# A change to a kernel

A Trainium2 kernel in raw Bass. Each change is traced through the code before it is run; then its result is given, and at the end why.

## The inputs

From the reference program:

~~~python
D_MODEL = 1024
BATCH = 1
SEQ = 512
DEPTH = 1
D_A = D_MODEL
K_A = 3
D_B = D_MODEL
K_B = 31
N_MEM = 256
N_HEADS = 4
HEAD_DIM = D_MODEL // N_HEADS
D_ATT = N_HEADS * HEAD_DIM
N_BRANCH = 3
D_FF = 2816
K_F = 3
EPS = 1e-6
IN_SPLITS = (3 * D_A, 3 * D_A + 2 * D_B, 3 * D_A + 2 * D_B + D_ATT)
D_IN = 3 * D_A + 2 * D_B + D_ATT + N_BRANCH * D_MODEL
N_MIXERS = 4
NEG = -1e30
BIG = 1e30
T5_BUCKETS = 32
T5_MAX_DIST = 128
ATTN_HEADS = 16
HEAD_DIM_2 = D_MODEL // ATTN_HEADS
KV_HEADS = 4
GQA = ATTN_HEADS // KV_HEADS
Q_BLOCK = 128
SWA_WINDOW = 128
RWKV_HEAD = 64
RWKV_HEADS = D_MODEL // RWKV_HEAD
RWKV_LORA_W = 64
RWKV_LORA_A = 64
RWKV_GN_EPS = 64e-5
NSA_CMP_LEN = 32
NSA_CMP_STRIDE = 16
NSA_CMP_HIDDEN = 128
NSA_SEL_LEN = 64
NSA_TOPK = 16
NSA_WINDOW = 512
NSA_SEL_QCHUNK = 64
LRU_WIDTH = 1280
LRU_BLOCKS = 16
LRU_BLOCK = LRU_WIDTH // LRU_BLOCKS
LRU_C = 8.0
CONV_WIDTH = 4
_drawn_inputs = setup_inputs
def setup_inputs(seed=0):
    out = dict(first_inputs(seed))
    for name, value in second_inputs(seed + 1).items():
        if name != "x":
            out[name + "_2"] = value
    return out
def setup_inputs(seed=0):
    import zlib
    import numpy as np
    out = dict(_drawn_inputs(seed))
    spreads = {}
    factors = {'norm_mix_g': 2.859,
     'norm_mem_g': 8.0,
     'b_gate': 8.0,
     'conv_b_bias': 4.177,
     'ln_b_g': 7.733,
     'ln_b_b': 8.0,
     'norm_ffn_g': 4.333,
     'norm_final_g': 2.913,
     'norm_g_2': 5.023,
     'a_sinks_2': 33.825}
    for name, (base, spread) in spreads.items():
        noise = np.random.default_rng([zlib.crc32(name.encode()), seed]).standard_normal(out[name].shape)
        drawn = base * np.exp(spread * noise) if base else spread * noise
        out[name] = __import__('jax').numpy.asarray(drawn.astype(out[name].dtype))
    for name, factor in factors.items():
        out[name] = (out[name] * factor).astype(out[name].dtype)
    return out
~~~

## The kernel

This version passes the check below. Parts that the changes do not touch are left out, as marked.

~~~python
from contextlib import ExitStack
import concourse.bass as bass
from concourse import mybir
F32 = mybir.dt.float32
F32R = mybir.dt.float32r
ALU = mybir.AluOpType
ACT = mybir.ActivationFunctionType
AX_X = mybir.AxisListType.X
P = 128
SEQ = 512
D = 1024
KT = D // P
MEM = 256
# ... lines 14 to 19 left out
UNIT = KT * P
SLOTS = 4
R_KV = 0
R_LONG = 4
# ... lines 24 to 30 left out
R_DOWN = 41
R_QKV = 47
R_Z = 50
R_LAST = 52
# ... lines 35 to 46 stand in the diff
CONV_Q = 4
CONV_SHORT = (6, 0, 2, 6, 0, 3)
CONV_A = (6, 5)
CONV_ENDS = 3
# ... lines 51 to 57 left out
_at = 0
for _name, _n in (("g_mix", KT), ("g_mem", KT), ("long_w", KT * TAPS), ("long_b", KT), ("ln_g", KT), ("ln_b", KT),
                  ("gate_b", 3 * KT), ("short_w", 3 * KT), ("g_ffn", KT), ("ffn_w", 3 * 2 * F_TILES),
                  ("g_final", KT), ("g_second", KT), ("g_last", KT), ("sinks", HEADS_B)):
# ... lines 62 to 68 stand in the diff
        top = [0]
        def sb(name, shape, dt, kb=None):
            n = 4
            for v in shape[1:]:
                n *= v
            if kb is None:
                at = TEMPS + top[0]
                top[0] += (n + 31) // 32 * 32
            else:
                at = int(kb * 1024)
            return nc.alloc_sbuf_tensor_at(name, shape, dt, offset=base + at)
        TEMPS = 185 * 1024
        def sem(name):
            return ctx.enter_context(nc.semaphore(name))
        raw = [sb(f"w_raw{s}", [P, UNIT], F32, 4 * s) for s in range(SLOTS)]
        w_high = sb("w_high", [P, SLOTS, UNIT], F32R, 16)
        w_low = sb("w_low", [P, SLOTS, UNIT], F32R, 32)
        h_high = sb("h_high", [P, KT, SEQ], F32R, 48)
        h_low = sb("h_low", [P, KT, SEQ], F32R, 64)
        long_u = sb("long_u", [P, KT, SEQ + 1], F32, 80)
        x_in = sb("x_in", [P, KT, SEQ], F32, 97)
# ... lines 90 to 92 left out
        mem_high = sb("mem_high", [P, KT, MEM], F32R, 113)
        mem_low = sb("mem_low", [P, KT, MEM], F32R, 121)
# ... lines 95 to 99 left out
        mem_in = sb("mem_in", [P, KT, MEM], F32, 161)
        k_mem = sb("k_mem", [P, KT, MEM], F32, 161)
        v_mem = sb("v_mem", [P, 2, D], F32, 169)
        v_high = sb("v_high", [P, 2, D], F32R, 161)
        v_low = sb("v_low", [P, 2, D], F32R, 169)
        k_high = ya_low[:, :, 0:MEM]
        k_low = ya_low[:, :, MEM:2 * MEM]
# ... lines 107 to 112 stand in the diff
        xg_high = sb("xg_high", [P, KT, SEQ], F32R, 145)
        xg_low = sb("xg_low", [P, KT, SEQ], F32R, 161)
        rstd_ffn = sb("rstd_ffn", [P, SEQ], F32, 177)
# ... lines 116 to 145 left out
        square = sb("square", [P, 2, SEQ], F32)
        sum_sq = sb("sum_sq", [P, SEQ], F32)
        stat_col = sb("stat_col", [P, 8], F32)
        root_col = sb("root_col", [P, 8], F32)
# ... lines 150 to 166 left out
        x_sum = part[:, 0, :]
        rstd_mem = gate[:, 0, 0:MEM]
        rstd2 = square[:, 0, :]
        probs_low = sb("probs_low", [P, 2, SEQ], F32R, square_at + 2)
        ones, ident = ones_sb[:, :], ident_sb[:, :]
        def col(name, j):
            return par[:, bass.ds(j + PARAMS[name], 1)]
        acc = ctx.enter_context(nc.psum_tensor("acc", [P, SLOTS, SEQ], F32))
        side = ctx.enter_context(nc.psum_tensor("side", [P, 4, SEQ], F32))
        strip_dram = nc.dram_tensor("strip_dram", [HEADS_B, 3 * P], F32, kind="Internal")
        rows_dram = nc.dram_tensor("rows_dram", [P, HEADS_B * 3 * P], F32, kind="Internal")
        landed = [sem(f"weights_landed{s}") for s in range(SLOTS)]
        first_landed = [sem(f"first_landed{c}") for c in range(CHUNKS)]
        chunk_high = sem("chunk_high")
        chunk_low = sem("chunk_low")
        weight_high = sem("weight_high")
# ... lines 183 to 191 stand in the diff
        squared = sem("squared")
        square_added = sem("square_added")
        sum_cleared = sem("sum_cleared")
        stat_done = sem("stat_done")
        stat_read = sem("stat_read")
        recip_done = sem("recip_done")
        root_done = sem("root_done")
        rstd_ready = sem("rstd_ready")
        scaled = sem("scaled")
        act_high = sem("act_high")
        act_low = sem("act_low")
# ... lines 203 to 253 left out
        rstd_mem_kept = sem("rstd_mem_kept")
# ... lines 255 to 295 left out
        def at_least(eng, s, n):
            if not isinstance(n, int) or n > 0:
                eng.wait_ge(s, n)
# ... lines 299 to 302 left out
        def take_window(act, it):
            p, n = it // 4, it % 4
            act.wait_ge(sw_pv, it + 1)
            act.activation(o2[:, 4 * p:4 * p + 4, n * P:(n + 1) * P],
                           acc[:, 2, :].rearrange("p (r c) -> p r c", r=4), ACT.Copy).then_inc(sw_out, 1)
        block = ctx.enter_context(nc.Block())
        @block.sync
# ... lines 310 to 316 stand in the diff
                sp.dma_start(raw[s][:, :], weights[s]).then_inc(landed[s], 16)
            def load(m, s):
# ... lines 319 to 336 stand in the diff
                sp.wait_ge(result_ready, t + 1)
                sp.dma_start(out[t * P:(t + 1) * P, 0:SEQ], result[:, t, 0:SEQ]).then_inc(stored, 16)
# ... lines 339 to 353 stand in the diff
            pool.dma_start(table_sb, table).then_inc(tables_landed, 16)
            pool.dma_start(onehot_sb, onehot[0:32, :]).then_inc(tables_landed, 16)
            pool.dma_start(neg_sb, onehot[32:48, :]).then_inc(tables_landed, 16)
# ... lines 357 to 363 left out
            pool.wait_ge(unit_done, 4 * R_QKV)
# ... lines 365 to 371 left out
        def _(act):
            def round_high(m, s):
                if isinstance(m, int) and m >= ROUNDS:
                    return
                act.wait_ge(landed[s], 16 * m + (16 if s >= 2 else 0))
                at_least(act, unit_done, 4 * m + (s - 3))
                act.activation(w_high[:, s, :], raw[s][:, :], ACT.Copy).then_inc(weight_high, 1)
            def ahead(m, s):
                round_high(m + (s + 2) // 4, (s + 2) % 4)
            def squares(norm, k, src, width, *waits):
                n = KT * norm + k
                for w in waits:
                    act.wait_ge(*w)
                at_least(act, square_added, n - 1)
# ... lines 386 to 392 stand in the diff
                    act.wait_ge(scaled, first - KT + k + 1)
                    act.activation(high[:, k, :], part[:, k % 2, 0:width], ACT.Copy).then_inc(act_high, 1)
            def gate_of(m, half, bias_col=None):
                act.wait_ge(unit_done, 4 * m + (2 * half + 1))
                at_least(act, taken[2 * half + 1], m)
                act.activation(gate[:, half, :], acc[:, 2 * half, :], ACT.Sigmoid,
                               bias=0.0 if bias_col is None else bias_col).then_inc(taken[2 * half], 1)
# ... lines 400 to 408 stand in the diff
                    at = c * CHUNK
                    act.activation(w_high[:, s, at:at + CHUNK], raw[s][:, at:at + CHUNK], ACT.Copy)\
                       .then_inc(chunk_high if c < CHUNKS - 1 else weight_high, 1)
                if c == 0:
                    act.wait_ge(par_landed, 16)
                act.wait_ge(mem_landed[c], 16)
# ... lines 415 to 448 stand in the diff
                for s in range(SLOTS):
                    ahead(m, s)
                    if s % 2 == 1:
                        gate_of(m, s // 2)
                        j = 2 * m + (s // 2 - 2 * R_LONG)
                        act.activation(k_high[:, j, :], k_mem[:, j, :], ACT.Copy).then_inc(key_high, 1)
            act.wait_ge(key_low, KT)
            for b in range(2):
                act.activation(v_high[:, b, :], v_mem[:, b, :], ACT.Copy).then_inc(value_high, 1)
            with act.Fori(R_Q, R_SHORT) as m:
                for s in range(SLOTS):
                    ahead(m, s)
                    act.wait_ge(unit_done, 4 * m + (s + 1))
                    act.activation(q_high[:, 4 * m + (s - 4 * R_Q), :], acc[:, s, :], ACT.Copy,
                                   scale=1.0 / 16).then_inc(query_high, 1)
# ... lines 464 to 514 left out
            def ln_work(m, s):
# ... lines 516 to 521 left out
                for k in LN_TILES.get(i, ()):
                    act.wait_ge(ln_scaled, k + 1)
                    act.activation(part[:, k % 2, :], part[:, k % 2, :], ACT.Silu, bias=col("ln_b", k),
                                   scale=col("ln_g", k)).then_inc(ln_silu, 1)
# ... lines 526 to 670 left out
        def _(pe):
            def product(m, s, moving, width=SEQ, blocks=range(KT), bank=None, first=True, last=True,
                        used=None, ready=None, skip=0, ends=True):
                bank = s if bank is None else bank
                pe.wait_ge(weight_low, 4 * m + (s + 1))
                if first:
                    at_least(pe, taken[bank], uses(m, bank) if used is None else used)
                for b, k in enumerate(blocks):
                    if ready:
                        pe.wait_ge(ready[0], ready[1] + k + 1)
                    for w, v in ((w_high, 0), (w_high, 1), (w_low, 0)):
                        mm = pe.matmul(acc[:, bank, 0:width], w[:, s, (skip + b) * P:(skip + b + 1) * P],
                                       moving[v][:, k, :], start=first and b == 0 and w is w_high and v == 0,
                                       stop=last and b == len(blocks) - 1 and w is w_low)
                if ends:
                    mm.then_inc(unit_done, 1)
            def two(m, s, moving, ready, width=SEQ, between={}):
# ... lines 688 to 690 left out
                for k in range(KT):
# ... lines 692 to 694 left out
                    for i in range(2):
                        for w, v in ((w_high, 0), (w_high, 1), (w_low, 0)):
                            mm = pe.matmul(acc[:, s + i, 0:width], w[:, s + i, k * P:(k + 1) * P],
                                           moving[v][:, k, :], start=k == 0 and w is w_high and v == 0,
                                           stop=k == KT - 1 and w is w_low)
                        if k == KT - 1:
                            mm.then_inc(unit_done, 1)
            def rows(m, s, still, tiles, of=None):
                pe.wait_ge(weight_low, 4 * m + (s + 2))
                for i in range(2):
                    at_least(pe, taken[s + i], uses(m, s + i))
                half = tiles // 2
                for t in range(tiles) if of is None else of:
                    at = 2 * P * (t % half)
                    for k in range(KT):
                        for v, w in ((0, w_high), (0, w_low), (1, w_high)):
                            mm = pe.matmul(acc[:, s + t // half, at:at + 2 * P], still[v][:, k, t * P:(t + 1) * P],
                                           w[:, s:s + 2, k * P:(k + 1) * P], start=k == 0 and v == 0 and w is w_high,
                                           stop=k == KT - 1 and v == 1)
# ... lines 714 to 720 stand in the diff
                    mm = pe.matmul(side[:, bank, t:t + 1], sums[:, t * P:(t + 1) * P], ones[:, 0:1],
# ... lines 722 to 728 stand in the diff
                                   start=True, stop=True)
# ... lines 730 to 735 stand in the diff
                    pe.wait_ge(chunk_low, 2 * c + 2)
# ... lines 737 to 770 stand in the diff
            with pe.Fori(R_LONG + 1, R_SHORT) as m:
                for s in range(SLOTS):
                    product(m, s, h)
            def attend(head, stage):
                if stage == 0:
                    for s in range(SLOTS):
                        pe.wait_ge(taken[s], R_SHORT)
                    at_least(pe, o_low_done, 2 * head)
                    pe.wait_ge(key_low, KT)
                    for t in range(4):
                        for d in range(2):
                            for query, key in ((q_high, k_high), (q_high, k_low), (q_low, k_high)):
                                mm = pe.matmul(side[:, t // 2, MEM * (t % 2):MEM * (t % 2) + MEM],
# ... lines 784 to 786 left out
                    mm.then_inc(scores_done, 1)
                if stage == 3:
                    pe.wait_ge(probs_ready, 4 * head + 4)
                    at_least(pe, turned_low, 2 * head)
                    for t in range(4):
                        for b in range(2):
                            mm = pe.transpose(side[:, 2 + b, t * P:(t + 1) * P], probs[:, t, b * P:(b + 1) * P],
                                              ident)
                    mm.then_inc(probs_turned, 1)
                if stage == 5:
                    pe.wait_ge(value_low, 2)
                    pe.wait_ge(turned_low, 2 * head + 2)
                    for d in range(2):
                        for b in range(2):
                            for i, (v, p) in enumerate(((v_high, probs_high[:, b, :]), (v_high, probs_low[:, b, :]),
                                                        (v_low, probs_high[:, b, :]))):
                                mm = pe.matmul(side[:, d, :], v[:, b, (2 * head + d) * P:(2 * head + d + 1) * P],
# ... lines 804 to 916 left out
            def outputs(it):
# ... lines 918 to 922 left out
                for half in range(2):
                    for b in blocks:
                        for e in range(2):
                            at, g = 64 * e, 2 * p + e
                            mm = pe.matmul(acc[at:at + 64, 2, MEM * half:MEM * (half + 1)],
# ... lines 928 to 950 left out
            def last(k, t, half):
                s, bank = k % 4, (acc if t < 2 else side)[:, 2 * (t % 2) + half, :]
                for o, w in ((o2_high, w_high), (o2_high, w_low), (o2_low, w_high)):
                    mm = pe.matmul(bank, o[:, k, t * P:(t + 1) * P], w[:, s, half * SEQ:(half + 1) * SEQ],
# ... lines 955 to 957 left out
            for k in range(LAST_BY_TILE):
                pe.wait_ge(weight_low, 4 * R_LAST + k + 1)
                pe.wait_ge(gated_low, k + 1)
                for t in (2, 3, 0, 1):
# ... lines 962 to 964 left out
                    if k == 0 and t == 1:
                        pe.wait_ge(sw_out, KT)
                        pe.wait_ge(taken[Z_BANK], uses(R_Z, 0) + KT)
                    for half in range(2):
                        mm = last(k, t, half)
                mm.then_inc(unit_done, 1)
            pe.wait_ge(weight_low, 4 * R_LAST + KT)
            pe.wait_ge(gated_low, KT)
            for t in range(4):
                for half in range(2):
                    for k in range(LAST_BY_TILE, KT):
                        mm = last(k, t, half)
                    mm.then_inc(last_done, 1)
        @block.vector
        def _(dve):
            def take_low(m, s):
                if isinstance(m, int) and m >= ROUNDS:
                    return
                dve.wait_ge(weight_high, 4 * m + (s + 1))
                dve.tensor_tensor(w_low[:, s, :], raw[s][:, :], w_high[:, s, :].bitcast(F32), ALU.subtract)\
                   .then_inc(weight_low, 1)
            def ahead(m, s):
                take_low(m + (s + 2) // 4, (s + 2) % 4)
            def clear_sum(n):
                dve.memset(sum_sq[:, :], 0.0).then_inc(sum_cleared, 1)
            def add_square(norm, k, slot, width=SEQ):
# ... lines 991 to 1008 stand in the diff
                                         ALU.mult, ALU.mult).then_inc(scaled, 1)
            def low_tile(first, k, high, low, width):
                dve.wait_ge(act_high, first + k + 1)
# ... lines 1012 to 1018 stand in the diff
                    if k:
                        low_tile(first, k - 1, high, low, width)
                low_tile(first, KT - 1, high, low, width)
            taps = list(range(1, TAPS)) + [0]
            def conv(tile, ops):
                for n in ops:
                    if n == TAPS:
                        dve.wait_ge(conv_step, 32 * tile + n)
                        dve.tensor_tensor(conv_sum, conv_sum, long_u[:, tile, 1:SEQ + 1], ALU.add)\
# ... lines 1028 to 1031 left out
                    if n == 0:
                        dve.wait_ge(taken[1 + 2 * (tile % 2)], R_LONG + tile // 2 + 1)
                        at_least(dve, conv_step, 32 * tile)
                        dve.tensor_scalar(conv_acc, long_u[:, tile, 0:SEQ], w, col("long_b", tile),
                                          ALU.mult, ALU.add).then_inc(conv_step, 1)
                    elif shift:
                        dve.wait_ge(conv_step, 32 * tile + n)
                        dve.scalar_tensor_tensor(conv_acc[:, shift:SEQ], long_u[:, tile, 1:SEQ + 1 - shift], w,
                                                 conv_acc[:, shift:SEQ], ALU.mult, ALU.add).then_inc(conv_step, 1)
                    else:
                        dve.wait_ge(conv_step, 32 * tile + n)
                        dve.scalar_tensor_tensor(long_u[:, tile, 1:SEQ + 1], long_u[:, tile, 1:SEQ + 1], w,
                                                 conv_acc, ALU.mult, ALU.add).then_inc(conv_step, 1)
            for c in range(CHUNKS):
                for s in range(2):
                    at = c * CHUNK
                    if c < CHUNKS - 1:
# ... lines 1049 to 1051 left out
                    dve.tensor_tensor(w_low[:, s, at:at + CHUNK], raw[s][:, at:at + CHUNK],
                                      w_high[:, s, at:at + CHUNK].bitcast(F32), ALU.subtract)\
                       .then_inc(chunk_low if c < CHUNKS - 1 else weight_low, 1)
                dve.wait_ge(par_landed, 16)
                for k in range(2 * c, 2 * c + 2):
                    dve.wait_ge(act_high, k + 1)
# ... lines 1058 to 1104 stand in the diff
                    conv(at[0] // steps, [at[0] % steps])
                    at[0] += 1
            for m in range(R_LONG, R_Q):
                for s in range(SLOTS):
                    ahead(m, s)
                    if m > R_LONG:
                        conv_by(CONV_LONG[s % 2])
                    if s % 2 == 1:
                        half = s // 2
                        dve.wait_ge(taken[s - 1], m + 1)
                        dve.wait_ge(unit_done, 4 * m + (s + 1))
                        dve.tensor_tensor(long_u[:, 2 * (m - R_LONG) + half, 1:SEQ + 1], acc[:, s, :],
                                          gate[:, half, :], ALU.mult).then_inc(taken[s], 1)
                        j = 2 * (m - R_LONG) + half
# ... lines 1119 to 1196 left out
            def mix_round(m, first, kind, extra=None):
                for s in range(SLOTS):
                    ahead(m, s)
                    if s % 2 == 1:
# ... lines 1201 to 1207 left out
                        else:
# ... lines 1209 to 1214 left out
                            dve.memset(small[:, 5, 0:1], 0.0).then_inc(taken[s], 1)
# ... lines 1216 to 1221 left out
            def ln_work(m, s):
# ... lines 1223 to 1226 left out
                if i == LN_MEAN:
                    dve.wait_ge(mean_done, 1)
                    dve.tensor_scalar(mean, side[:, 2, :], 1.0 / D, None, ALU.mult).then_inc(mean_read, 1)
                    dve.wait_ge(mean_read, 1)
                if i in LN_CENTRE:
                    for k in LN_CENTRE[i]:
                        dve.tensor_tensor(long_u[:, k, 1:SEQ + 1], long_u[:, k, 1:SEQ + 1], mean,
                                          ALU.subtract).then_inc(centred, 1)
                    for k in LN_CENTRE[i]:
                        add_square(N_LN, k, k % 2)
# ... lines 1237 to 1243 stand in the diff
                       .then_inc(ln_scaled, 1)
                for k in LN_TILES.get(i, ()):
                    dve.wait_ge(ln_high, k + 1)
# ... lines 1247 to 1256 left out
            with dve.Fori(R_MIX_B, R_OUT) as m:
                mix_round(m, R_MIX_B, 2, merge_low)
            dve.wait_ge(x_again, 16)
            def residual_round(m, first, norm, dst, src, gained=False):
                for s in range(SLOTS):
                    ahead(m, s)
                    n = 4 * m + (s - 4 * first)
                    dve.wait_ge(unit_done, 4 * m + (s + 1))
                    dve.tensor_tensor(dst[:, n, :], acc[:, s, :], src[:, n, :], ALU.add).then_inc(taken[s], 1)
                    add_square(norm, n, s % 2)
                    if gained:
                        dve.wait_ge(gained_high, n + 1)
                        dve.scalar_tensor_tensor(xg_low[:, n, :], dst[:, n, :], col("g_ffn", n),
                                                 xg_high[:, n, :].bitcast(F32), ALU.mult, ALU.subtract)\
                           .then_inc(gained_low, 1)
            with dve.Fori(R_OUT, R_UP) as m:
                residual_round(m, R_OUT, N_FFN, x1, x1, True)
# ... lines 1274 to 1280 stand in the diff
                if opening:
                    dve.wait_ge(rstd_ffn_kept, 1)
                    for s in range(2):
                        ahead(m, s + 2)
                        dve.wait_ge(unit_done, 4 * m + s + 1)
                        dve.tensor_tensor(square[:, s, :], acc[:, s, :], rstd_ffn[:, :], ALU.mult)\
                           .then_inc(first_scaled, 1)
                        dve.wait_ge(first_scaled, s + 1)
                        dve.memset(small[:, 5, 0:1], 0.0).then_inc(taken[s], 1)
                for s in range(SLOTS):
                    if not opening and not (second and s == 0):
                        ahead(m, s)
                    first_pair = opening and s < 2
                    u = square[:, s, :] if first_pair else acc[:, s, :]
# ... lines 1295 to 1299 left out
                    dve.scalar_tensor_tensor(y[:, 1:SEQ], u[:, 0:SEQ - 1], col("ffn_w", w + 1), y[:, 1:SEQ],
                                             ALU.mult, ALU.add).then_inc(ffn_step, 1)
# ... lines 1302 to 1321 left out
            def down_body(i):
                for e in range(12):
                    m, s, n = 3 * i + (R_DOWN + e // 4), e % 4, 4 * i + e // 3
                    ahead(m, s)
                    if e % 3 == 2:
# ... lines 1327 to 1335 left out
                        dve.scalar_tensor_tensor(xn_low[:, n, :], x2[:, n, :], gain2[:, n:n + 1],
                                                 xn_high[:, n, :].bitcast(F32), ALU.mult, ALU.subtract)\
                           .then_inc(act_low, 1)
# ... lines 1339 to 1343 left out
            dve.tensor_tensor(gain2[:, :], g_final, g_second, ALU.mult).then_inc(gain2_done, 1)
            down_body(0)
            dve.wait_ge(strip_done, 1)
            dve.tensor_tensor(strip, side[0:HEADS_B, 2, 0:3 * P], neg_sb, ALU.add).then_inc(strip_ready, 1)
            down_body(1)
            def root_times(k):
                dve.wait_ge(unit_done, 4 * R_QKV + k + 1)
                dst, scale = (q2[:, k, :], 1.0 / 8) if k < KT else (k2[:, k - KT, :], 1.0)
                dve.scalar_tensor_tensor(dst, acc[:, k % 4, :], scale, rstd2, ALU.mult, ALU.mult)\
# ... lines 1353 to 1362 stand in the diff
            dve.wait_ge(second_step, 1)
            dve.reciprocal(stat_col[:, 4:8], stat_col[:, 4:8]).then_inc(second_step, 1)
            dve.reciprocal(stat_col[:, 0:4], stat_col[:, 0:4]).then_inc(recip_done, 1)
            clear_sum(N_FINAL + 1)
            for m in range(R_QKV, R_Z):
                for s in range(SLOTS):
                    k = 4 * (m - R_QKV) + s
                    if k > 1:
                        ahead(m, s)
                    if k == 2:
                        dve.wait_ge(rstd2_ready, 1)
                        dve.tensor_copy(rstd2, side[:, 2, :]).then_inc(rstd2_kept, 1)
# ... lines 1375 to 1381 stand in the diff
                    if 4 <= k:
                        n = k - 4
                        dve.wait_ge(y_turned, n + 1)
                        t, at = n // 2, SEQ * (n % 2)
                        dve.scalar_tensor_tensor(y_rows[:, t, at:at + SEQ], side[:, n % 2, :], root_col[:, t:t + 1],
                                                 g_final_rows[:, at:at + SEQ], ALU.mult, ALU.mult)\
                           .then_inc(y_ready, 1)
            dve.wait_ge(bias_landed, 16)
            def biased(step):
# ... lines 1391 to 1394 left out
                at_least(dve, sw_turned, step - 2)
                for r in range(4):
                    at, head = MEM * (r % 2), 4 * (2 * p + r // 2) + 2 * half + r % 2
# ... lines 1398 to 1556 left out
~~~

## The check

Each version is built for the chip and then run in the instruction-level simulator with its race detector on. The run must end, and the outputs must be finite and agree with the reference within bounds. A version can fail by a data race, a semaphore race, a deadlock, NaN or inf, wrong values, a read of memory that it has not written, or a refusal by the build. The simulator fills memory that was never written with NaN and refuses most reads of bytes that still belong to an earlier tile.

## Change 1, to the kernel above

~~~diff
--- before.py
+++ after.py
@@ -35,12 +35,6 @@
 ROUNDS = 54
 DOWN_SKIPS = 4
 LAST_BY_TILE = 5
-X_TILES = {12: (0, 1), 13: (2, 3), 14: (4, 5), 15: (6, 7)}
-X_SQUARES = {4: (0, 1), 5: (2, 3), 9: (6, 7)}
-X_SQUARES_EARLY = {8: (4, 5)}
-X_ROOT = 10
-K_TILES = {4: (0, 1, 2, 3), 5: (4,), 6: (5,), 7: (6,)}
-K_TILES_EARLY = {8: (7,)}
 CHUNKS = 4
 CHUNK = UNIT // CHUNKS
 CONV_LONG = (5, 4)
@@ -62,7 +56,7 @@
     PARAMS[_name] = _at
     _at += _n
 N_PARAMS = _at
-N_MEM, N_X, N_LN, N_FFN, N_FINAL, N_LAST = range(6)
+N_MEM, N_X, N_LN, N_FFN, N_FINAL, N_LAST = range(-2, 4)
 def build(nc, weights, x, mem, params, consts, table, onehot, rows_g, out):
     with ExitStack() as ctx:
         base = 16512
@@ -107,6 +101,8 @@
         merged = sb("merged", [P, KT, SEQ], F32, 161)
         m_high = sb("m_high", [P, KT, SEQ], F32R, 97)
         m_low = sb("m_low", [P, KT, SEQ], F32R, 113)
+        mem_sq = sb("mem_sq", [P, CHUNKS, 2 * MEM], F32, 48)
+        x_sq = sb("x_sq", [P, KT, SEQ], F32, 64)
         x1 = sb("x1", [P, KT, SEQ], F32, 80)
         f_high = sb("f_high", [P, F_TILES, SEQ], F32R, 97)
         f_low = sb("f_low", [P, F_TILES, SEQ], F32R, 141)
@@ -183,9 +179,13 @@
         weight_low = sem("weight_low")
         unit_done = sem("unit_done")
         taken = [sem(f"result_taken{s}") for s in range(SLOTS)]
-        x_landed = [sem(f"x_landed{i}") for i in range(2)]
+        x_landed = [sem(f"x_landed{i}") for i in range(4)]
         x_again = sem("x_again")
         mem_landed = [sem(f"mem_landed{i}") for i in range(CHUNKS)]
+        mem_squared = sem("mem_squared")
+        mem_added = sem("mem_added")
+        x_squared = sem("x_squared")
+        x_added = sem("x_added")
         par_landed = sem("par_landed")
         consts_landed = sem("consts_landed")
         pads_set = sem("pads_set")
@@ -310,7 +310,6 @@
         def _(sp):
             for c in range(CHUNKS):
                 at = c * CHUNK
-                sp.dma_start(mem_in[:, 2 * c:2 * c + 2, :], mem[:, 2 * c:2 * c + 2, :]).then_inc(mem_landed[c], 16)
                 for s in range(2):
                     sp.dma_start(raw[s][:, at:at + CHUNK], weights[s, :, at:at + CHUNK]).then_inc(first_landed[c], 16)
             for s in range(2, SLOTS):
@@ -319,18 +318,16 @@
                 sp.wait_ge(weight_low, 4 * m + (s - 3))
                 sp.dma_start(raw[s][:, :], weights[4 * m + s]).then_inc(landed[s], 16)
             def load_x(i):
-                sp.dma_start(x_in[:, 4 * i:4 * i + 4, :], x[:, 4 * i:4 * i + 4, :]).then_inc(x_landed[i], 16)
+                sp.dma_start(x_in[:, 2 * i:2 * i + 2, :], x[:, 2 * i:2 * i + 2, :]).then_inc(x_landed[i], 16)
+            load_x(0)
+            load_x(1)
             load(1, 0)
             load(1, 1)
-            load_x(0)
+            load_x(2)
             load(1, 2)
             load(1, 3)
-            load(2, 0)
-            load(2, 1)
-            load_x(1)
-            load(2, 2)
-            load(2, 3)
-            with sp.Fori(3, ROUNDS) as m:
+            load_x(3)
+            with sp.Fori(2, ROUNDS) as m:
                 for s in range(SLOTS):
                     load(m, s)
             for t in range(4):
@@ -339,15 +336,15 @@
             sp.wait_ge(stored, 16 * 8)
         @block.gpsimd
         def _(pool):
+            pool.dma_start(ones, consts[:, 0:P]).then_inc(consts_landed, 16)
+            pool.dma_start(ident, consts[:, P:2 * P]).then_inc(consts_landed, 16)
             pool.memset(long_u[:, :, 0:1], 0.0).then_inc(pads_set, 1)
             pool.memset(conv_sum, 0.0).then_inc(pads_set, 1)
-            pool.memset(x_sum, 0.0).then_inc(pads_set, 1)
-            pool.wait_ge(pads_set, 3)
-            for k in range(KT):
-                pool.wait_ge(squared, KT * N_X + k + 1)
-                pool.wait_ge(square_added, KT * N_X + k)
-                pool.tensor_tensor(x_sum, x_sum, square[:, k % 2, :], ALU.add)\
-                    .then_inc(square_added, 1)
+            for k in range(1, KT):
+                pool.wait_ge(x_squared, k + 1)
+                at_least(pool, x_added, k - 1)
+                pool.tensor_tensor(x_sum, x_sum if k > 1 else x_sq[:, 0, :], x_sq[:, k, :], ALU.add)\
+                    .then_inc(x_added, 1)
             pool.wait_ge(ln_low, KT)
             pool.dma_start(x1[:, :, :], x).then_inc(x_again, 16)
             pool.wait_ge(ffn_low, F_TILES)
@@ -386,7 +383,7 @@
                 act.activation(square[:, k % 2, 0:width], src, ACT.Square).then_inc(squared, 1)
             def root(norm, n=SEQ // P):
                 cols, _ = stats(norm, n)
-                act.wait_ge(recip_done, norm + 1)
+                act.wait_ge(recip_done, norm + 3)
                 act.activation(root_col[:, cols], stat_col[:, cols], ACT.Sqrt).then_inc(root_done, 1)
             def high_tiles(first, high, width):
                 for k in range(KT):
@@ -400,9 +397,12 @@
             def x_high(k):
                 act.wait_ge(scaled, k + 1)
                 act.activation(h_high[:, k, :], part[:, k % 2, :], ACT.Copy).then_inc(act_high, 1)
+            def load_memory(c):
+                act.dma_start(mem_in[:, 2 * c:2 * c + 2, :], mem[:, 2 * c:2 * c + 2, :]).then_inc(mem_landed[c], 16)
+            load_memory(0)
             act.dma_start(par[:, :], params).then_inc(par_landed, 16)
-            act.dma_start(ones, consts[:, 0:P]).then_inc(consts_landed, 16)
-            act.dma_start(ident, consts[:, P:2 * P]).then_inc(consts_landed, 16)
+            for c in range(1, CHUNKS):
+                load_memory(c)
             for c in range(CHUNKS):
                 act.wait_ge(first_landed[c], 32)
                 for s in range(2):
@@ -415,34 +415,52 @@
                 for k in range(2 * c, 2 * c + 2):
                     act.activation(mem_high[:, k, :], mem_in[:, k, :], ACT.Copy, scale=col("g_mem", k))\
                        .then_inc(act_high, 1)
-            def mem_squares(j):
-                if j == 3:
-                    act.wait_ge(square_added, 2)
-                act.activation((sum_sq if j == 0 else square[:, j % 2, :]).rearrange("p (a b) -> p a b", a=2),
-                               mem_in[:, 2 * j:2 * j + 2, :], ACT.Square).then_inc(squared, 2)
+            def unit_high(*units):
+                for i in units:
+                    round_high(i // 4, i % 4)
+            def mem_squares(c):
+                act.activation(mem_sq[:, c, :].rearrange("p (a b) -> p a b", a=2), mem_in[:, 2 * c:2 * c + 2, :],
+                               ACT.Square).then_inc(mem_squared, 1)
+            def x_squares(i):
+                act.wait_ge(x_landed[i], 16)
+                for k in (2 * i, 2 * i + 1):
+                    act.activation(x_sq[:, k, :], x_in[:, k, :], ACT.Square).then_inc(x_squared, 1)
+            def take_values(v):
+                act.wait_ge(unit_done, 2 * SLOTS + 2 * v + 2)
+                for t in range(2):
+                    src = side[:, v, 2 * P * t:2 * P * (t + 1)] if v < 2 else acc[:, 2 * (v - 2) + t, 0:2 * P]
+                    act.activation(v_mem[:, t, 2 * P * v:2 * P * (v + 1)], src, ACT.Copy,
+                                   scale=root_col[:, 4 + t:5 + t]).then_inc(taken[2 * (v % 2) + t], 1)
+            unit_high(2)
             mem_squares(0)
             mem_squares(1)
-            for m in range(R_KV, R_LONG):
-                for s in range(SLOTS):
-                    for k in X_SQUARES_EARLY.get(4 * m + s, ()):
-                        squares(N_X, k, x_in[:, k, :], SEQ, (x_landed[k // 4], 16))
-                    ahead(m, s)
-                    if m == 0 and s < 2:
-                        mem_squares(2 + s)
-                    if m == 0 and s == 2:
-                        root(N_MEM, MEM // P)
-                    for k in X_SQUARES.get(4 * m + s, ()):
-                        squares(N_X, k, x_in[:, k, :], SEQ, (x_landed[k // 4], 16))
-                    if 4 * m + s == X_ROOT:
-                        root(N_X)
-                    for k in X_TILES.get(4 * m + s, ()):
-                        x_high(k)
-                    if m >= 2 and s % 2 == 1:
-                        act.wait_ge(unit_done, 4 * m + s + 1)
-                        at = 4 * P * (m - 2) + 2 * P * (s // 2)
-                        for t in range(2):
-                            act.activation(v_mem[:, t, at:at + 2 * P], acc[:, s - 1 + t, 0:2 * P], ACT.Copy,
-                                           scale=root_col[:, 4 + t:5 + t]).then_inc(taken[s - 1 + t], 1)
+            unit_high(3)
+            mem_squares(2)
+            mem_squares(3)
+            x_squares(0)
+            unit_high(4, 5)
+            x_squares(1)
+            unit_high(6)
+            x_squares(2)
+            unit_high(7)
+            x_squares(3)
+            unit_high(8)
+            root(N_MEM, MEM // P)
+            unit_high(9, 10, 11)
+            root(N_X)
+            for k in range(2):
+                x_high(k)
+            take_values(0)
+            unit_high(12, 13)
+            for k in range(2, 5):
+                x_high(k)
+            take_values(1)
+            unit_high(14, 15)
+            for k in range(5, KT):
+                x_high(k)
+            take_values(2)
+            unit_high(16, 17)
+            take_values(3)
             for s in range(SLOTS):
                 act.wait_ge(taken[s], 2)
             with act.Fori(R_LONG, R_Q) as m:
@@ -714,7 +732,12 @@
                 if t == tiles - 1:
                     mm.then_inc(unit_done, 2)
             def total(norm, width):
-                pe.wait_ge(square_added, KT * (norm + 1))
+                if norm == N_MEM:
+                    pe.wait_ge(mem_added, CHUNKS)
+                elif norm == N_X:
+                    pe.wait_ge(x_added, KT - 1)
+                else:
+                    pe.wait_ge(square_added, KT * (norm + 1))
                 bank = stats(norm, 1)[1]
                 sums = x_sum if norm == N_X else sum_sq
                 for t in range(width // P):
@@ -722,7 +745,7 @@
                                    start=True, stop=True)
                 mm.then_inc(stat_done, 1)
             def spread(norm, width):
-                pe.wait_ge(root_done, norm + 1)
+                pe.wait_ge(root_done, norm + 3)
                 cols, bank = stats(norm, width // P)
                 for t in range(width // P):
                     mm = pe.matmul(side[:, bank, t * P:(t + 1) * P], root_col[:, cols][:, t:t + 1].broadcast_to((P, P)), ident,
@@ -730,6 +753,30 @@
                 mm.then_inc(rstd_ready, 1)
             h = (h_high, h_low)
             memory = (mem_high, mem_low)
+            def key_part(i, k):
+                s, at = i % 4, MEM * (i // 4)
+                for w, v in ((w_high, 0), (w_high, 1), (w_low, 0)):
+                    mm = pe.matmul(acc[:, s, at:at + MEM], w[:, s, k * P:(k + 1) * P], memory[v][:, k, :],
+                                   start=k == 0 and w is w_high and v == 0, stop=k == KT - 1 and w is w_low)
+                if k == KT - 1:
+                    mm.then_inc(unit_done, 1)
+            def key_unit(i):
+                pe.wait_ge(weight_low, i + 1)
+                for k in range(KT):
+                    key_part(i, k)
+            def value_rows(v, t):
+                m, s = R_KV + 2 + v // 2, 2 * (v % 2)
+                pe.wait_ge(weight_low, 4 * m + s + 2)
+                if v >= 2:
+                    pe.wait_ge(taken[s + t], m)
+                dst = side[:, v, 2 * P * t:2 * P * (t + 1)] if v < 2 else acc[:, s + t, 0:2 * P]
+                for k in range(KT):
+                    for o, w in ((mem_high, w_high), (mem_high, w_low), (mem_low, w_high)):
+                        mm = pe.matmul(dst, o[:, k, t * P:(t + 1) * P], w[:, s:s + 2, k * P:(k + 1) * P],
+                                       start=k == 0 and o is mem_high and w is w_high,
+                                       stop=k == KT - 1 and o is mem_low)
+                if t == 1:
+                    mm.then_inc(unit_done, 2)
             for k in range(KT):
                 c = k // 2
                 if k % 2 == 0 and c < CHUNKS - 1:
@@ -737,34 +784,22 @@
                 if k == 2 * CHUNKS - 2:
                     pe.wait_ge(weight_low, 2)
                 pe.wait_ge(act_low, k + 1)
-                for s in range(2):
-                    for w, v in ((w_high, 0), (w_high, 1), (w_low, 0)):
-                        mm = pe.matmul(acc[:, s, 0:MEM], w[:, s, k * P:(k + 1) * P], memory[v][:, k, :],
-                                       start=k == 0 and w is w_high and v == 0, stop=k == KT - 1 and w is w_low)
-                    if k == KT - 1:
-                        mm.then_inc(unit_done, 1)
+                for i in range(2):
+                    key_part(i, k)
+            for i in range(2, 6):
+                key_unit(i)
             pe.wait_ge(consts_landed, 32)
-            for i in range(2, SLOTS):
-                product(0, i, memory, MEM)
             total(N_MEM, MEM)
-            for s in range(2):
-                pe.wait_ge(weight_low, 4 + s + 1)
-                for k in range(KT):
-                    for w, v in ((w_high, 0), (w_high, 1), (w_low, 0)):
-                        mm = pe.matmul(side[:, s, 0:MEM], w[:, s, k * P:(k + 1) * P], memory[v][:, k, :],
-                                       start=k == 0 and w is w_high and v == 0, stop=k == KT - 1 and w is w_low)
-                mm.then_inc(unit_done, 1)
-                if s == 0:
-                    spread(N_MEM, MEM)
-            for s in range(2, SLOTS):
-                product(1, s, memory, MEM)
-            rows(R_KV + 2, 0, memory, 2)
-            rows(R_KV + 2, 2, memory, 2, range(1))
+            key_unit(6)
+            spread(N_MEM, MEM)
+            key_unit(7)
             total(N_X, SEQ)
-            rows(R_KV + 2, 2, memory, 2, range(1, 2))
+            value_rows(0, 0)
             spread(N_X, SEQ)
-            for s in (0, 2):
-                rows(R_KV + 3, s, memory, 2)
+            value_rows(0, 1)
+            for v in range(1, 4):
+                for t in range(2):
+                    value_rows(v, t)
             two(R_LONG, 0, h, (act_low, KT))
             for s in range(2, SLOTS):
                 product(R_LONG, s, h)
@@ -991,18 +1026,18 @@
                 n = k + KT * norm
                 dve.wait_ge(squared, n + 1)
                 at_least(dve, square_added, n)
-                dve.wait_ge(sum_cleared, norm)
+                dve.wait_ge(sum_cleared, norm + 1)
                 dve.tensor_tensor(sum_sq[:, 0:width], sum_sq[:, 0:width], square[:, slot, 0:width], ALU.add)\
                    .then_inc(square_added, 1)
             def mean_square(norm, width):
                 n = width // P
                 cols, bank = stats(norm, n)
-                dve.wait_ge(stat_done, norm + 1)
+                dve.wait_ge(stat_done, norm + 3)
                 dve.tensor_scalar(stat_col[:, cols], side[:, bank, 0:n], 1.0 / D, EPS, ALU.mult, ALU.add)\
                    .then_inc(stat_read, 1)
-                dve.wait_ge(stat_read, norm + 1)
+                dve.wait_ge(stat_read, norm + 3)
                 dve.reciprocal(stat_col[:, cols], stat_col[:, cols]).then_inc(recip_done, 1)
-                if norm != N_X:
+                if norm >= N_LN:
                     clear_sum(norm + 1)
             def scale_tile(first, k, src, gain, width):
                 dve.scalar_tensor_tensor(part[:, k % 2, 0:width], src, col(gain, k), side[:, 3, 0:width],
@@ -1012,7 +1047,7 @@
                 dve.tensor_tensor(low[:, k, :], part[:, k % 2, 0:width], high[:, k, :].bitcast(F32), ALU.subtract)\
                    .then_inc(act_low, 1)
             def scale_all(norm, first, src, gain, high, low, width):
-                dve.wait_ge(rstd_ready, norm + 1)
+                dve.wait_ge(rstd_ready, norm + 3)
                 for k in range(KT):
                     at_least(dve, act_low, first + k - 1)
                     scale_tile(first, k, src[:, k, :], gain, width)
@@ -1058,47 +1093,55 @@
                     dve.scalar_tensor_tensor(mem_low[:, k, :], mem_in[:, k, :], col("g_mem", k),
                                              mem_high[:, k, :].bitcast(F32), ALU.mult, ALU.subtract)\
                        .then_inc(act_low, 1)
-            def add_mem_squares(j):
-                dve.wait_ge(squared, 2 * j + 2)
-                at_least(dve, square_added, 2 * j - 2)
-                dve.tensor_tensor(sum_sq[:, :], sum_sq[:, :], square[:, j % 2, :], ALU.add).then_inc(square_added, 2)
-            def take_k(k):
-                if k == 0:
-                    dve.wait_ge(rstd_ready, N_MEM + 1)
-                    dve.tensor_copy(rstd_mem, side[:, 2, 0:MEM]).then_inc(rstd_mem_kept, 1)
-                    dve.wait_ge(rstd_mem_kept, 1)
-                dve.wait_ge(unit_done, k + 1)
-                bank = side[:, k - 4, 0:MEM] if k in (4, 5) else acc[:, k % 4, 0:MEM]
-                dve.tensor_tensor(k_mem[:, k, :], bank, rstd_mem, ALU.mult).then_inc(taken[k % 4], 1)
+            def unit_low(*units):
+                for i in units:
+                    take_low(i // 4, i % 4)
+            def add_mem_squares(c):
+                dve.wait_ge(mem_squared, c + 1)
+                at_least(dve, mem_added, c - 1)
+                dve.tensor_tensor(sum_sq[:, :], sum_sq[:, :] if c > 1 else mem_sq[:, 0, :], mem_sq[:, c, :], ALU.add)\
+                   .then_inc(mem_added, 1)
+            def take_k(*tiles):
+                for k in tiles:
+                    dve.wait_ge(unit_done, 4 + k % 4 + 1)
+                    dve.tensor_tensor(k_mem[:, k, :], acc[:, k % 4, MEM * (k // 4):MEM * (k // 4 + 1)], rstd_mem,
+                                      ALU.mult).then_inc(taken[k % 4], 1)
+            def x_tiles(*tiles):
+                for k in tiles:
+                    if k > 1:
+                        dve.wait_ge(act_low, KT + k - 1)
+                    scale_tile(KT, k, x_in[:, k, :], "g_mix", SEQ)
+                    if k:
+                        low_tile(KT, k - 1, h_high, h_low, SEQ)
+            unit_low(2)
             add_mem_squares(1)
-            for m in range(R_KV, R_LONG):
-                for s in range(SLOTS):
-                    i = 4 * m + s
-                    for k in K_TILES_EARLY.get(i, ()):
-                        take_k(k)
-                    ahead(m, s)
-                    if i < 2:
-                        add_mem_squares(2 + i)
-                    if i == 1:
-                        dve.wait_ge(square_added, 6)
-                        dve.tensor_tensor(sum_sq[:, 0:MEM], sum_sq[:, 0:MEM], sum_sq[:, MEM:2 * MEM], ALU.add)\
-                           .then_inc(square_added, 2)
-                    if i == 2:
-                        mean_square(N_MEM, MEM)
-                    for k in K_TILES.get(i, ()):
-                        take_k(k)
-                    if i == X_ROOT:
-                        mean_square(N_X, SEQ)
-                    for k in X_TILES.get(i, ()):
-                        if k == 0:
-                            dve.wait_ge(rstd_ready, N_X + 1)
-                        if k > 1:
-                            dve.wait_ge(act_low, KT + k - 1)
-                        scale_tile(KT, k, x_in[:, k, :], "g_mix", SEQ)
-                        if k:
-                            low_tile(KT, k - 1, h_high, h_low, SEQ)
+            unit_low(3)
+            add_mem_squares(2)
+            add_mem_squares(3)
+            dve.wait_ge(mem_added, CHUNKS - 1)
+            dve.tensor_tensor(sum_sq[:, 0:MEM], sum_sq[:, 0:MEM], sum_sq[:, MEM:2 * MEM], ALU.add)\
+               .then_inc(mem_added, 1)
+            unit_low(4, 5, 6, 7, 8)
+            mean_square(N_MEM, MEM)
+            unit_low(9)
+            dve.wait_ge(rstd_ready, 1)
+            dve.tensor_copy(rstd_mem, side[:, 2, 0:MEM]).then_inc(rstd_mem_kept, 1)
+            dve.wait_ge(rstd_mem_kept, 1)
+            take_k(0, 4, 1, 5)
+            unit_low(10)
+            take_k(2, 6)
+            unit_low(11)
+            mean_square(N_X, SEQ)
+            take_k(3, 7)
+            dve.wait_ge(rstd_ready, 2)
+            x_tiles(0, 1, 2)
+            unit_low(12, 13)
+            x_tiles(3, 4, 5)
+            unit_low(14, 15)
+            x_tiles(6, 7)
             low_tile(KT, KT - 1, h_high, h_low, SEQ)
-            dve.wait_ge(pads_set, 3)
+            unit_low(16, 17)
+            dve.wait_ge(pads_set, 2)
             steps = TAPS + 1
             def conv_by(n, at=[0]):
                 for _ in range(n):
@@ -1237,7 +1280,7 @@
                 if i == LN_ROOT:
                     mean_square(N_LN, SEQ)
                 if i == LN_ROOT + 1:
-                    dve.wait_ge(rstd_ready, N_LN + 1)
+                    dve.wait_ge(rstd_ready, N_LN + 3)
                 for k in LN_TILES.get(i, ()):
                     at_least(dve, ln_low, k - 1)
                     dve.tensor_tensor(part[:, k % 2, :], long_u[:, k, 1:SEQ + 1], side[:, 3, :], ALU.mult)\
@@ -1274,7 +1317,7 @@
             for s in range(2):
                 ahead(R_UP, s)
             mean_square(N_FFN, SEQ)
-            dve.wait_ge(rstd_ready, N_FFN + 1)
+            dve.wait_ge(rstd_ready, N_FFN + 3)
             dve.tensor_copy(rstd_ffn[:, :], side[:, 3, :]).then_inc(rstd_ffn_kept, 1)
             scale_all(N_FFN, 2 * KT, x1, "g_ffn", h_high, h_low, SEQ)
             def up_round(m, opening=False, second=False):
@@ -1353,10 +1396,10 @@
                    .then_inc(taken[k % 4], 1)
             for s in range(2):
                 ahead(R_QKV, s)
-            dve.wait_ge(stat_done, N_FINAL + 1)
+            dve.wait_ge(stat_done, N_FINAL + 3)
             dve.tensor_scalar(stat_col[:, 0:4], side[:, 3, 0:4], 1.0 / D, EPS, ALU.mult, ALU.add)\
                .then_inc(stat_read, 1)
-            dve.wait_ge(stat_read, N_FINAL + 1)
+            dve.wait_ge(stat_read, N_FINAL + 3)
             dve.wait_ge(gained_stat, 1)
             dve.scalar_tensor_tensor(stat_col[:, 4:8], stat_col[:, 0:4], EPS * D, side[:, 2, 0:4],
                                      ALU.mult, ALU.add).then_inc(second_step, 1)
@@ -1375,7 +1418,7 @@
                         dve.wait_ge(rstd2_kept, 1)
                         for j in range(2):
                             root_times(j)
-                        dve.wait_ge(root_done, N_FINAL + 1)
+                        dve.wait_ge(root_done, N_FINAL + 3)
                         dve.wait_ge(rows_landed, 16)
                     if 2 <= k < KT + 2:
                         root_times(k)
~~~

### Trace

1. Hunks in diff order.
- The X/K schedule tables go. `N_MEM..N_LAST` become -2..3.
- New aliases: `mem_sq` at 48 KB (8 KB) and `x_sq` at 64 KB (16 KB). `x_landed` grows to 4, and four semaphores are added.
- SP: memory loads leave, x comes in quarters, and `Fori(2, ROUNDS)` follows.
- Pool: takes the `ones`/`ident` loads, and the x sum now reads `x_sq`.
- ACT: issues the memory loads; flat schedule of `unit_high`, squares, roots, `x_high`, `take_values`.
- PE: K units in both halves of `acc` banks 0-3, values 0-1 in `side` banks 0-1, values 2-3 in `acc`.
- DVE: flat schedule with `take_k` from `acc`; norm offsets become +3 for stat, recip, root and rstd, and +1 for `sum_cleared`.

2. Norm counters. `norm + 3` gives 1, 2, 3, 4, 5, 6, the numbers that `norm + 1` gave before. `squared` and `square_added` now start at N_LN = 0: k = 0 waits `squared` 1, and the total waits 8. The mem and x increments moved to other semaphores, so these bases agree. Lines using the constants inside left-out regions, and the body of `stats`, are not visible.

3. Is `sum_cleared` short by one? The old N_LN add waited for 2, while the printed old clear before it (N_MEM) gave 1, so a left-out line supplies another. The diff removes no `clear_sum` call, only the N_MEM condition. Now N_LN waits for 1, met by that left-out clear. `mean_square(N_LN)` makes 2, which N_FFN waits for; its clear makes 3 for N_FINAL; `clear_sum(N_FINAL + 1)` makes 4. The counts close. The exact place of the left-out clear is not shown.

4. Alias lifetimes. `mem_sq` covers 48-56 KB, inside `h_high`. ACT first writes `h_high[0]` after `scaled` 1. DVE reaches that scale after `stat_done` 1, and PE's total waited `mem_added` 4, so every read of `mem_sq` has finished. `x_sq` covers 64-80 KB, exactly `h_low`. `low_tile` writes there after `stat_done` 2, which follows `x_added` 7, the last Pool read. `long_u` begins at 80. No overlap remains.

5. Sums. Memory: c=1 waits `mem_squared` 2 and writes `mem_sq[0] + mem_sq[1]` into `sum_sq`, so nothing uninitialised is read. c=2 waits `mem_added` 1, c=3 waits 2, the fold waits 3 and makes 4; total waits 4. X: Pool k=1 waits `x_squared` 2 and writes `x_sum`; k=2 waits `x_added` 1; k=7 waits 6 and makes 7, what total wants. `scale_tile(0)` overwrites `part[0]` only after `rstd_ready` 2. The dropped `x_sum` memset is not missed, and `pads_set` ends at 2, as DVE now waits.

6. Loads. ACT issues `mem_in` itself and waits `mem_landed[c]` before reading; DVE reads behind `act_high`. `consts_landed` still reaches 32 before total and spread. These were uncast HWDGE loads, and the Trainium skill (DMA: Bandwidth & Descriptors) lets GpSimd issue plain DMAs too. SP: `x_landed[3]` follows `load(1, 3)`, which waits `weight_low` 4. `landed` counts per slot are unchanged since m=2 joins the loop.

7. Weight units. ACT rounds 2, 3, 4, 5, ... 17 once each, in order; DVE takes 2..17 in order; the long loop's `ahead(4, 0)` continues at 18. Unit i waits `unit_done >= i-3`. Unit 12 needs 9 and value 0 brings 10; unit 14 needs 11 and value 1 brings 12; unit 16 needs 13 and value 2 brings 14; unit 17 needs 14. Slots are free in time.

8. K in PSUM. Unit 4 starts with `start=True` in bank 0 while unit 0's finished result sits in columns 0:256. Is that result lost? The Trainium skill (PSUM — Partial Sum Buffer) says the first matmul clears bits, not data, and unit 0 accumulates no more. It survives. `take_k` for tiles 0 and 4 waits `unit_done` 5; 1 and 5 wait 6; 2 and 6 wait 7; 3 and 7 wait 8. DVE therefore never reads a bank that PE still writes. The two t halves of `side` bank v are sequential groups, safe in the same way.

9. `taken` has increments from two engines. Bank 0 gets K0 and K4 from DVE and value 0 from ACT. Can a wait be met by the wrong ones? `value_rows(2, 0)` waits `taken[0] >= 3`, exactly all three, since value 2's increment comes after it. Banks 1, 2, 3 work alike, the latter two with value 1. ACT's later `taken[s] >= 2` runs after `take_values(3)` waited `unit_done` 16, behind those PE waits, so all four increments per bank are already ordered. This also orders the `take_k` reads of `gate[:, 0]` before `gate_of` writes it.

10. Deadlock walk, start. ACT's unit 8 needs `unit_done` 5 (K unit 4, which waits on no `taken`) and `landed[0]` 32, whose load waits `weight_low` 5, given by DVE's unit 4. DVE takes unit 8, then waits `stat_done` 1; PE's total follows K unit 5 and `consts_landed`. ACT's root follows. PE runs K unit 6 and spreads; ACT rounds unit 9; DVE takes unit 9, copies `rstd_mem`, then takes K and units 10 and 11.

11. Middle and end. Total(N_X) follows K unit 7; DVE's reciprocal meets ACT's `root(N_X)`. `value_rows(0, 0)` needs only `weight_low` 10. DVE `x_tiles(0,1,2)` needs `act_high` up to 10, given by `x_high(0)`, `x_high(1)`. ACT then waits `unit_done` 10 and rounds 12 and 13, which DVE takes. `x_tiles(3,4,5)` needs `act_high` 13, from `x_high(4)`. ACT's `x_high(5)` wants `scaled` 6, already made; `x_tiles(6, 7)` needs 15, then the last low tile 16. Value 2 needs `weight_low` 14, value 3 needs 16, both taken earlier. Everything reaches `unit_done` 16 = 4 * R_LONG and `taken` 4 per bank.

12. ACT uses `root_col[:, 4+t]` as a pointer scale, written by ACT itself. `take_values(0)` waits `unit_done` 10, issued by PE after `spread(N_MEM)` waited `root_done` 1, so the write is complete. `k_mem` over `mem_in` at 161 KB: the first `take_k` follows `rstd_ready` 1, behind `mem_squared` 4 and the copies. `spread(N_X)` rewrites `side` bank 3 after the stat read that precedes `root_done` 2.

13. Six semaphores are added; the total cannot be formed from the printed lines. Pool's new adds touch SBUF only, and the PE operands keep the old shapes.

14. No fault is found. The riskiest new access is the reuse of `acc` by `value_rows(2, t)` and `value_rows(3, t)` over K halves; `pe.wait_ge(taken[s + t], m)` with m = 3 closes it. The remaining risk lies in left-out uses of the renumbered norms. The forecast is a pass.

Verdict before the run: it passes the check (chance of passing: 87 in 100).

### Result

The version passed the check. It also gave the right result on a Trainium2 chip.

## Why change 1 passed

A near version failed with a data race:

~~~text
PsumBankConflict: PSUM bank conflict (core 0): DVE READ(acc) and the earlier PE WRITE(acc) both use PSUM bank 3, partitions 0-31, and nothing orders them: the earlier instruction is PE instruction #196 and engine DVE is only synchronized with PE instructions through #172.
Prior Instruction I-1974 :  PE Matmult out=[dt.float32@acc_set+1792:[[2048, 128], [1, 256]]] in=[dt.float32r@mem_high_62_set+1792:[[2048, 128], [1, 256]], dt.float32r@w_low_54_set+3968:[[4096, 128], [1, 128]]] start_tensor_calc=False stop_tensor_calc=True tile_size=(128, 128) tile_position=(0, 0)  update:S[unit_done]++1
[cut]
~~~

From that version to this one:

~~~diff
--- before.py
+++ after.py
@@ -1104,5 +1104,5 @@
             def take_k(*tiles):
                 for k in tiles:
-                    dve.wait_ge(unit_done, k + 1)
+                    dve.wait_ge(unit_done, 4 + k % 4 + 1)
                     dve.tensor_tensor(k_mem[:, k, :], acc[:, k % 4, MEM * (k // 4):MEM * (k // 4 + 1)], rstd_mem,
                                       ALU.mult).then_inc(taken[k % 4], 1)
@@ -1128,10 +1128,10 @@
             dve.tensor_copy(rstd_mem, side[:, 2, 0:MEM]).then_inc(rstd_mem_kept, 1)
             dve.wait_ge(rstd_mem_kept, 1)
-            take_k(0, 1, 2, 3)
+            take_k(0, 4, 1, 5)
             unit_low(10)
-            take_k(4, 5, 6)
+            take_k(2, 6)
             unit_low(11)
             mean_square(N_X, SEQ)
-            take_k(7)
+            take_k(3, 7)
             dve.wait_ge(rstd_ready, 2)
             x_tiles(0, 1, 2)
~~~

The tight place is each `acc` bank, which now holds two K tiles. `key_part` writes unit i into bank `i % 4` at column `MEM * (i // 4)`, so unit 7 writes the upper half of bank 3 while tile 3's result waits in the lower half. The DVE read of either half must follow both units. `dve.wait_ge(unit_done, 4 + k % 4 + 1)` does that: tiles 3 and 7 both wait for 8.

In the near version the line was `dve.wait_ge(unit_done, k + 1)`, so tile 3 waited only for 4. Its message names a DVE read against PE #196 in bank 3. The output offset 1792 is 3 * 512 + 256, and the `w_low` offset 3968 is 3 * 1024 + 7 * 128, so the write is the last matmul of unit 7. The read is likely `take_k(3)`. Synchronization through #172 ends 24 matmuls earlier, one K unit, which is likely `spread(N_MEM, MEM)` seen through `rstd_ready`. That wait already covered units 4 to 6, hence banks 0 to 2.

The message states the conflict by bank and partitions; the printed part gives the write's address but not the read's. The Trainium skill's PSUM page agrees: disjoint columns of one bank × quadrant still collide. Later value writes into these banks are held by `pe.wait_ge(taken[s + t], m)` with m = 3.

The trace in hindsight. The forecast was right. Step 8 decided it: it gave the waits 5, 6, 7 and 8 per bank, which is the line that separates this version from the near one. Step 9 closed the reuse of the banks by the value products, with three increments recounted correctly.

Step 9 overstates one point: "all four increments per bank are already ordered". The PE waits order three; the fourth is ACT's own from `take_values(2)` or `take_values(3)`, and its completion is shown by no wait there. ACT's `taken[s] >= 2` is met by the three.

Steps 2, 3 and 12 lean on the left-out `stats`, a left-out clear and other left-out uses of the norms. The result settles these doubts for the simulator run, and the outputs were also right on the chip.

To carry over. When two results are packed into the halves of one PSUM bank, check that each read by another engine waits for the last matmul into that whole bank, unless the matmuls that come after the read wait for it, and that the next write waits for both reads.
